# A change to a kernel

A Trainium2 kernel in Tile for eight cores. Each change is traced through the code before it is run; then its result is given, and at the end why.

## The inputs

From the reference program:

~~~python
D_MODEL = 2048
BATCH = 1
SEQ = 256
DEPTH = 1
BRANCH_W = D_MODEL // 2
N_BRANCHES = 3
CONV_A_WIDTH = 31
ATT_PATTERNS = ((128, 1), (512, 4), (2048, 16))
ATT_GROUPS = len(ATT_PATTERNS)
ATT_HEADS = 8
ATT_HEAD_DIM = BRANCH_W // ATT_HEADS
ATT_W = ATT_GROUPS * ATT_HEADS * ATT_HEAD_DIM
ATT_BLOCK = 128
CONV_C_WIDTH = 3
OFF_Q = 2 * BRANCH_W
OFF_K = OFF_Q + ATT_W
OFF_V = OFF_K + ATT_W
OFF_C = OFF_V + ATT_W
OFF_G = OFF_C + 3 * BRANCH_W
N_IN = OFF_G + N_BRANCHES * D_MODEL
MOE_EXPERTS = 64
MOE_TOPK = 8
MOE_GROUPS = 8
MOE_TOPK_GROUPS = 4
MOE_FFN = D_MODEL // 8
MOE_SHARED_FFN = MOE_FFN
MOE_ROUTED_SCALE = 2.5
MOE_BLOCK = 128
LN_EPS = 1e-5
NEG_INF = -1e30
kernel_name = "hybrid_gated_conformer_dilated_shortconv_moe"
_drawn_inputs = setup_float32
def setup_float32(seed: int = 0) -> dict:
    key = jax.random.key(0)
    ks = jax.random.split(key, 21)
    L, D, F = DEPTH, D_MODEL, MOE_FFN
    beta = (8.0 * DEPTH) ** -0.25
    def nrm(k, shape, scale):
        return jax.random.normal(k, shape, jnp.float32) * scale
    return {
        "x": nrm(ks[0], (BATCH, SEQ, D), 1.0),
        "w_in": nrm(ks[1], (L, D, N_IN), D ** -0.5),
        "conv_a_w": nrm(ks[2], (L, CONV_A_WIDTH, BRANCH_W), CONV_A_WIDTH ** -0.5),
        "conv_a_b": nrm(ks[3], (L, BRANCH_W), 0.01),
        "ln_a_g": 1.0 + nrm(ks[4], (L, BRANCH_W), 0.01),
        "ln_a_b": nrm(ks[5], (L, BRANCH_W), 0.01),
        "conv_c_w": nrm(ks[6], (L, CONV_C_WIDTH, BRANCH_W), CONV_C_WIDTH ** -0.5),
        "w_branch": nrm(ks[7], (L, N_BRANCHES, BRANCH_W, D), BRANCH_W ** -0.5),
        "w_out": nrm(ks[8], (L, D, D), D ** -0.5 * beta),
        "ln1_g": 1.0 + nrm(ks[9], (L, D), 0.01),
        "ln1_b": nrm(ks[10], (L, D), 0.01),
        "router_w": nrm(ks[11], (L, D, MOE_EXPERTS), D ** -0.5),
        "router_bias": nrm(ks[12], (L, MOE_EXPERTS), 0.01),
        "w_gate": nrm(ks[13], (L, MOE_EXPERTS, D, F), D ** -0.5),
        "w_up": nrm(ks[14], (L, MOE_EXPERTS, D, F), D ** -0.5),
        "w_down": nrm(ks[15], (L, MOE_EXPERTS, F, D), F ** -0.5 * beta),
        "ws_gate": nrm(ks[16], (L, D, MOE_SHARED_FFN), D ** -0.5),
        "ws_up": nrm(ks[17], (L, D, MOE_SHARED_FFN), D ** -0.5),
        "ws_down": nrm(ks[18], (L, MOE_SHARED_FFN, D), MOE_SHARED_FFN ** -0.5 * beta),
        "ln2_g": 1.0 + nrm(ks[19], (L, D), 0.01),
        "ln2_b": nrm(ks[20], (L, D), 0.01),
    }
def setup_float32(seed=0):
    import zlib
    import numpy as np
    out = dict(_drawn_inputs(seed))
    spreads = {}
    factors = {'conv_a_b': 3.419, 'ln_a_g': 4.488, 'ln_a_b': 10.77, 'ln2_g': 33.893, 'ln2_b': 33.377}
    for name, (base, spread) in spreads.items():
        noise = np.random.default_rng([zlib.crc32(name.encode()), seed]).standard_normal(out[name].shape)
        drawn = base * np.exp(spread * noise) if base else spread * noise
        out[name] = __import__('jax').numpy.asarray(drawn.astype(out[name].dtype))
    for name, factor in factors.items():
        out[name] = (out[name] * factor).astype(out[name].dtype)
    return out
def setup_inputs():
    return {k: jnp.asarray(v).astype(jnp.bfloat16) for k, v in setup_float32(0).items()}
~~~

## The kernel

This version passes the check below.

~~~python
import math
import ml_dtypes
import numpy as np
import concourse.bass as bass
import concourse.tile as tile
from concourse import mybir
BF = mybir.dt.bfloat16
F32 = mybir.dt.float32
I32 = mybir.dt.int32
ACT = mybir.ActivationFunctionType
ALU = mybir.AluOpType
AX = mybir.AxisListType
SH = ("core_a", "core_b", "hbm")
ALPHA = 2.0 ** 0.25
EPS = 1e-5
OFF_G = 14336
DEPTH = 4
def input_shard_spec():
    return {
        "conv_a_w": (None, None, SH),
        "conv_a_b": (None, SH),
        "ln_a_g": (None, SH),
        "ln_a_b": (None, SH),
        "conv_c_w": (None, None, SH),
        "w_branch": (None, None, None, SH),
        "w_out": (None, SH, None),
        "w_gate": (None, SH, None, None),
        "w_up": (None, SH, None, None),
        "w_down": (None, SH, None, None),
    }
def _const_bf():
    c = np.zeros((128, 12, 128), np.float32)
    c[:, 0] = np.eye(128)
    c[:, 8] = np.triu(np.ones((128, 128)), 1) + 512 * np.eye(128)
    c[:, 9] = 1.0
    c[:, 10:12] = np.arange(256).reshape(1, 2, 128)
    q = np.arange(128)[:, None]
    k = np.arange(128)[None, :]
    for g, dil in enumerate((1, 4, 16)):
        same = (q - k) % dil == 0
        c[:, 1 + g] = np.where((k <= q) & same, 0.0, -1e30)
        c[:, 4 + g] = np.where(same & ((k >= q) if g == 0 else True), 0.0, -1e30)
    return c.reshape(128, 1536).astype(ml_dtypes.bfloat16)
def _const_f32():
    c = np.zeros((128, 4, 128), np.float32)
    c[:, 0] = np.eye(128)
    p = np.arange(128)
    c[:, 1] = (p[:, None] % 32 == p[None, :] % 32) / 2048.0
    c[:, 3, 0] = 512 + p
    c[:, 3, 1] = 640 + p
    c[:, 2] = 1.0
    return c.reshape(128, 512)
def _tab():
    e0 = [0, 1, 11, 12, 13, 2, 5, 18]
    e1 = [8, 3, 6, 9, 4, 7, 10, 19]
    t = np.zeros((8, 4), np.int32)
    t[:, 0] = e0
    t[:, 1] = e1
    t[7, 2] = 1
    return t
def kernel(tc, ins, outs):
    nc = tc.nc
    out = outs[0]
    x = ins["x"][0]
    w_in = ins["w_in"][0]
    cbf_d = nc.inline_tensor(_const_bf(), name="cbf")
    cf_d = nc.inline_tensor(_const_f32(), name="cf32")
    tab_d = nc.inline_tensor(_tab(), name="tab")
    from contextlib import ExitStack
    with ExitStack() as es:
        pool = lambda name, bufs, **kw: es.enter_context(tc.tile_pool(name=name, bufs=bufs, **kw))
        cst = pool("cst", 1)
        ring = pool("ring", 20)
        wk = pool("wk", 1)
        psum = pool("ps", 4, space=bass.MemoryType.PSUM)
        def gu(shape, dt=F32):
            return psum.tile(shape, dt, name="gu", tag="gu", bufs=4)
        def keep_warm(n):
            p = psum.tile([128, 512], F32, name="ps", tag="ps")
            for _ in range(n):
                nc.tensor.matmul(p[:], ident, xT[:, 0:2, :].rearrange("p a b -> p (a b)"), start=True, stop=True)
        def ps(shape, dt=F32, **kw):
            return psum.tile(shape, dt, name="ps", tag="ps", **kw)
        X0 = cst.tile([128, 8, 256], BF, name="X0")
        X1 = cst.tile([128, 8, 2, 256], BF, name="X1")
        G8 = cst.tile([128, 8, 4], F32, name="G8")
        AC = [cst.tile([128, 8, 256], BF, name=f"AC{n}") for n in range(3)]
        RS = cst.tile([128, 8, 512], BF, name="RS")
        HA = cst.tile([128, 4, 2, 512], BF, name="HA")
        W2 = cst.tile([128, 2, 8], F32, name="W2")
        Z = cst.tile([128, 16, 256], BF, name="Z")
        nc.gpsimd.memset(Z[:], 0.0)
        MX = Z[:].rearrange("p a b -> p (a b)")
        cbf = cst.tile([128, 12, 128], BF, name="cbf")
        cbf_v = cbf_d[:, :].rearrange("p (a b) -> p a b", a=12)
        nc.scalar.dma_start(out=cbf[:, 0:1, :], in_=cbf_v[:, 0:1, :])
        xn = wk.tile([128, 2, 2048], BF, name="xn", tag="xn")
        xr = x.rearrange("(t p) d -> p t d", p=128)
        for q in range(4):
            nc.scalar.dma_start(out=xn[:, :, q * 512:(q + 1) * 512], in_=xr[:, :, q * 512:(q + 1) * 512])
        pid = nc.partition_id()
        blk0 = nc.sync.value_load(tab_d[bass.ds(pid, 1), 0:1], min_val=0, max_val=19)
        cf = cst.tile([128, 4, 128], F32, name="cf")
        ident = cbf[:, 0, :]
        identf = cf[:, 0, :]
        blkones = cf[:, 1, :]
        wq = []
        gate = [None]
        SYNC = mybir.DependencyInfo(mybir.DependencyClass.Sync, mybir.DependencyReason.DATA)
        def wdma(dst, src):
            d = nc.sync.dma_start(out=dst, in_=src)
            if gate[0] is not None:
                tc.add_manual_dep(d.ins, gate[0].name, SYNC)
                gate[0] = None
            if len(wq) >= DEPTH:
                tc.add_manual_dep(d.ins, wq[-DEPTH].name, SYNC)
            wq.append(d.ins)
        def wload(src, shape):
            t = ring.tile([128, 2048], BF, name="w", tag="w")
            v = t[:]
            if len(shape) == 2:
                v = v.rearrange("p (a b) -> p a b", b=shape[1])
            h = shape[0] // 2
            for a in range(2):
                wdma(v[:, a * h:a * h + h], src[:, a * h:a * h + h])
            return v
        win_k = w_in.rearrange("(k p) c -> p k c", p=128)
        def win_piece(col):
            return [wload(win_k[:, 8 * h:8 * h + 8, bass.ds(col, 256)], (8, 256)) for h in range(2)]
        pieces = [win_piece(blk0 * 1024 + 256 * j) for j in range(4)]
        blk1 = nc.sync.value_load(tab_d[bass.ds(pid, 1), 1:2], min_val=0, max_val=19)
        pieces += [win_piece(blk1 * 1024 + 256 * j) for j in range(4)]
        gpieces = [win_piece(pid * 256 + OFF_G + 2048 * n) for n in range(2)]
        wb = [wload(ins["w_branch"][0, n].rearrange("(r p) d -> p r d", p=128), (8, 256)) for n in range(3)]
        wo = [wload(ins["w_out"][0, 128 * j:128 * j + 128, :], (2048,)) for j in range(2)]
        kr = lambda nm, e: ins[nm][0, e].rearrange("(k p) f -> p k f", p=128)
        wg, wu, wd = [], [], []
        def load_gu(e):
            wg.append([wload(kr("w_gate", e)[:, 8 * h:8 * h + 8], (8, 256)) for h in range(2)])
            wu.append([wload(kr("w_up", e)[:, 8 * h:8 * h + 8], (8, 256)) for h in range(2)])
        def load_down(hh):
            wd.append([[wload(ins["w_down"][0, 4 * hh + 2 * g:4 * hh + 2 * g + 2, :, 512 * q:512 * q + 512].rearrange("e (f p) d -> p (e f) d", p=128), (4, 512))
                        for g in range(2)] for q in range(4)])
        wsg = [wload(ins["ws_gate"][0].rearrange("(k p) f -> p k f", p=128)[:, 8 * h:8 * h + 8], (8, 256)) for h in range(2)]
        wsu = [wload(ins["ws_up"][0].rearrange("(k p) f -> p k f", p=128)[:, 8 * h:8 * h + 8], (8, 256)) for h in range(2)]
        wsd = [wload(ins["ws_down"][0, 128 * j:128 * j + 128, :], (2048,)) for j in range(2)]
        load_gu(0)
        load_gu(1)
        ET = mybir.EngineType
        order = es.enter_context(tc.manual_schedule(engines={ET.PE, ET.Activation, ET.DVE}))
        is7v = nc.vector.value_load(tab_d[bass.ds(pid, 1), 2:3], min_val=0, max_val=1)
        is7a = nc.scalar.value_load(tab_d[bass.ds(pid, 1), 2:3], min_val=0, max_val=1)
        warm = cst.tile([1, 2], F32, name="warm")
        nc.vector.memset(warm[:], 0.0)
        nc.scalar.activation(warm[:, 0:1], warm[:, 1:2], ACT.Tanh)
        xT = wk.tile([128, 16, 256], BF, name="xT", tag="xT")
        for g in range(4):
            pt = ps([128, 4, 256], BF)
            for kk in range(4):
                for t in range(2):
                    k = 4 * g + kk
                    nc.tensor.transpose(pt[:, kk, 128 * t:128 * t + 128], xn[:, t, 128 * k:128 * k + 128], ident)
            (nc.vector.tensor_copy if g % 2 else nc.scalar.copy)(xT[:, 4 * g:4 * g + 4, :], pt[:])
        rows = cst.tile([37, 128], BF, name="rows")
        nc.scalar.dma_start(out=rows[0:31, :], in_=ins["conv_a_w"][0])
        nc.scalar.dma_start(out=rows[31:34, :], in_=ins["conv_c_w"][0])
        nc.scalar.dma_start(out=rows[34:35, :], in_=ins["conv_a_b"][:, :])
        nc.scalar.dma_start(out=rows[35:36, :], in_=ins["ln_a_g"][:, :])
        nc.scalar.dma_start(out=rows[36:37, :], in_=ins["ln_a_b"][:, :])
        nc.scalar.dma_start(out=cf[:], in_=cf_d[:, :].rearrange("p (a b) -> p a b", a=4))
        nc.scalar.dma_start(out=cbf[:, 1:, :], in_=cbf_v[:, 1:, :])
        lnp = cst.tile([128, 4, 512], BF, name="lnp")
        for j, nm in enumerate(("ln1_g", "ln1_b", "ln2_g", "ln2_b")):
            nc.scalar.dma_start(out=lnp[:, j, :],
                                in_=ins[nm][0].rearrange("(q o c) -> q o c", q=4, o=1).broadcast_to([4, 32, 512]))
        xs = cst.tile([128, 512], BF, name="xs")
        nc.scalar.dma_start(out=xs[:], in_=x[bass.ds(pid * 32, 32), :].rearrange("i (q c) -> q i c", q=4))
        rwb = cst.tile([128, 16, 64], BF, name="rwb")
        nc.scalar.dma_start(out=rwb[:], in_=ins["router_w"][0].rearrange("(k p) e -> p k e", p=128))
        rbias = cst.tile([32, 64], BF, name="rbias")
        nc.scalar.dma_start(out=rbias[:], in_=ins["router_bias"][:, :].broadcast_to([32, 64]))
        def proj_half(p, pc, t):
            for k in range(16):
                nc.tensor.matmul(p[:, t, :], pc[k // 8][:, k % 8, 128 * t:128 * t + 128], xT[:, k, :],
                                 start=(k == 0), stop=(k == 15))
        def proj_piece(pc):
            p = gu([128, 2, 256])
            for t in range(2):
                for k in range(16):
                    nc.tensor.matmul(p[:, t, :], pc[k // 8][:, k % 8, 128 * t:128 * t + 128], xT[:, k, :],
                                     start=(k == 0), stop=(k == 15))
            return p
        groups = [list(range(8))]
        shared = [X0, X1, G8, *AC, RS, HA, W2]
        with tc.collective(replica_groups=groups, shared_outs=[s[:] for s in shared], sems=18) as cc:
            sems = list(cc.sems)
            def bcast(dst, src, **kw):
                s = sems.pop()
                inc = cc.remote_dma_broadcast_einops(dst, src, remote_sem=s, **kw)
                cc.wait_inc(s, inc, acquire=[dst])
            def evac(j, p):
                for t in range(2):
                    T = 2 * j + t
                    d = (T % 2) * 8 + T // 2 - T
                    pos = T + (is7v if j < 4 else is7a) * d if d else T
                    (nc.vector.tensor_copy if j < 4 else nc.scalar.copy)(Z[:, bass.ds(pos, 1), :], p[:, t:t + 1, :])
            G = [wk.tile([128, 2, 256], F32, name=f"G{n}", tag="G", bufs=3) for n in range(3)]
            act = [wk.tile([128, 256], BF, name=f"act{n}") for n in range(3)]
            F = lambda shape, nm, **kw: wk.tile(shape, F32, name=nm, **kw)
            for j in range(4):
                evac(j, proj_piece(pieces[j]))
                if j == 0:
                    pp = ps([128, 64], BF)
                    nc.tensor.transpose(pp[:, 0:37], rows[:, :], ident[0:37, 0:37])
                    prm = cst.tile([128, 37], F32, name="prm")
                    nc.vector.tensor_copy(prm[:, 31:35], pp[:, 31:35])
                    nc.vector.tensor_scalar(prm[:, 0:31], pp[:, 0:31], 0.5, None, ALU.mult)
                    nc.vector.tensor_scalar(prm[:, 35:37], pp[:, 35:37], 0.5, None, ALU.mult)
            bcast(X0[:], Z[:, 0:8, :], rearrange="R p S f -> S p R f")
            for j in range(4, 8):
                evac(j, proj_piece(pieces[j]))
                if j == 4:
                    th = F([128, 256], "th")
                    nc.scalar.activation(th[:], X0[:, 1, :], ACT.Tanh, scale=0.5)
                    ap_ = F([128, 286], "apad")
                    nc.vector.memset(ap_[:, 0:30], 0.0)
                    nc.vector.scalar_tensor_tensor(ap_[:, 30:286], th[:], 1.0, X0[:, 0, :], ALU.add, ALU.mult)
                    ca = F([128, 2, 256], "ca", tag="ca")
                    cg = F([128, 256], "cg")
                    ct = F([128, 256], "ct")
                    NG = 5
                    nc.vector.tensor_scalar(ca[:, 0], ap_[:, 0:256], prm[:, 0:1], prm[:, 34:35], ALU.mult, ALU.add)
                    nc.vector.tensor_scalar(ca[:, 1], ap_[:, 1:257], prm[:, 1:2], None, ALU.mult)
                    nc.gpsimd.tensor_scalar(cg[:], ap_[:, 31 - NG:287 - NG], prm[:, 31 - NG:32 - NG], None, ALU.mult)
                    for tp in range(32 - NG, 31):
                        nc.gpsimd.tensor_scalar(ct[:], ap_[:, tp:tp + 256], prm[:, tp:tp + 1], None, ALU.mult)
                        nc.gpsimd.tensor_tensor(cg[:], cg[:], ct[:], ALU.add)
                    for tp in range(2, 31 - NG):
                        c_ = ca[:, tp % 2]
                        nc.vector.scalar_tensor_tensor(c_, ap_[:, tp:tp + 256], prm[:, tp:tp + 1], c_, ALU.mult, ALU.add)
                    nc.vector.tensor_tensor(ca[:, 0], ca[:, 0], ca[:, 1], ALU.add)
                    nc.vector.tensor_tensor(ca[:, 0], ca[:, 0], cg[:], ALU.add)
                    nc.vector.tensor_tensor(ca[:, 1], ca[:, 0], ca[:, 0], ALU.mult)
                    cp = F([128, 258], "cp")
                    nc.vector.memset(cp[:], 0.0)
                    nc.gpsimd.tensor_tensor(cp[:, 2:258], X0[:, 3, :], X0[:, 4, :], ALU.mult)
                    cacc = F([128, 256], "cacc")
                    nc.gpsimd.tensor_scalar(cacc[:], cp[:, 0:256], prm[:, 31:32], None, ALU.mult)
                    for tp in range(1, 3):
                        nc.gpsimd.tensor_scalar(ct[:], cp[:, tp:tp + 256], prm[:, 31 + tp:32 + tp], None, ALU.mult)
                        nc.gpsimd.tensor_tensor(cacc[:], cacc[:], ct[:], ALU.add)
                    nc.gpsimd.tensor_tensor(act[2][:], cacc[:], X0[:, 2, :], ALU.mult)
            bcast(X1[:, :, 1, :], Z[:, 8:16, :], rearrange="R p S f -> S p R f")
            p = proj_piece(gpieces[0])
            nc.scalar.activation(G[0][:], p[:], ACT.Tanh, scale=0.5)
            pst = ps([128, 4])
            for a in range(2):
                for t in range(2):
                    nc.tensor.matmul(pst[:, 2 * a + t:2 * a + t + 1], ca[:, a, 128 * t:128 * t + 128], cf[:, 2, 0:1], start=True, stop=True)
            st1 = F([128, 4], "st1")
            nc.scalar.copy(st1[:], pst[:])
            bcast(G8[:], st1[:], repeat="R p f -> S p R f")
            bcast(AC[2][:], act[2][:], repeat="R p f -> S p R f")
            bcast(X1[:, :, 0, :], Z[:, 0:8, :], rearrange="R p S f -> S p R f")
            pg1 = gu([128, 2, 256])
            proj_half(pg1, gpieces[1], 0)
            Q = [X0[:, 5, :], X1[:, 1, 1, :], X1[:, 4, 1, :]]
            K = [X0[:, 6, :], X1[:, 2, 1, :], X1[:, 5, 1, :]]
            V = [X1[:, 0, 1, :], X1[:, 3, 1, :], X1[:, 6, 1, :]]
            scale = 128.0 ** -0.5
            S_ = [ps([128, 4, 128]), ps([128, 4, 128]), ps([128, 4, 128])]
            blocks = [[(g, kt) for g in range(3) for kt in range(qt + 1)] for qt in range(2)]
            for qt in range(2):
                for b, (g, kt) in enumerate(blocks[qt]):
                    o = S_[qt + b // 4][:, b % 4, :]
                    mask = cbf[:, 1 + g, :] if kt == qt else cbf[:, 4 + g, :]
                    nc.tensor.matmul(o, Q[g][:, 128 * qt:128 * qt + 128], K[g][:, 128 * kt:128 * kt + 128], start=True, stop=False)
                    nc.tensor.matmul(o, ident, mask, start=False, stop=True)
            vt = wk.tile([128, 3, 2, 128], BF, name="vt")
            pv = ps([128, 3, 2, 128], BF)
            for g in range(3):
                for t in range(2):
                    nc.tensor.transpose(pv[:, g, t, :], V[g][:, 128 * t:128 * t + 128], ident)
            proj_half(pg1, gpieces[1], 1)
            mx = [F([128, 6], f"mx{qt}") for qt in range(2)]
            P = [wk.tile([128, 6, 128], BF, name=f"P{qt}", tag=f"P{qt}") for qt in range(2)]
            SV = [[(S_[0][:, 0:3, :], slice(0, 3))], [(S_[1][:], slice(0, 4)), (S_[2][:, 0:2, :], slice(4, 6))]]
            for qt in range(2):
                m = mx[qt]
                for i, (v, _) in enumerate(SV[qt]):
                    nc.vector.tensor_reduce(m[:, i:i + 1], v, AX.XY, ALU.max)
                if qt:
                    nc.vector.tensor_tensor(m[:, 0:1], m[:, 0:1], m[:, 1:2], ALU.max)
                nc.vector.tensor_scalar(m[:, 2:3], m[:, 0:1], -scale, None, ALU.mult)
                for i, (v, sl) in enumerate(SV[qt]):
                    nc.scalar.activation(P[qt][:, sl], v, ACT.Exp, bias=m[:, 2:3], scale=scale, accum_out=m[:, 3 + i:4 + i])
                if qt == 0:
                    nc.scalar.copy(vt[:], pv[:])
            a4 = F([128, 4], "a4")
            nc.vector.tensor_reduce(a4[:], G8[:].rearrange("p r f -> p f r"), AX.X, ALU.add)
            nc.vector.tensor_scalar(a4[:], a4[:], 1.0 / 1024, None, ALU.mult)
            b4 = F([128, 4], "b4")
            half = F([128, 2], "half")
            nc.vector.memset(half[:], -0.5)
            nc.vector.tensor_tensor(b4[:, 2:4], a4[:, 0:2], a4[:, 0:2], ALU.mult)
            nc.vector.scalar_tensor_tensor(b4[:, 0:2], a4[:, 2:4], EPS, b4[:, 2:4], ALU.add, ALU.subtract)
            r4 = F([128, 4], "r4")
            nc.gpsimd.tensor_tensor(r4[:, 0:2], b4[:, 0:2], half[:], ALU.pow)
            nc.vector.scalar_tensor_tensor(r4[:, 2:4], a4[:, 0:2], -1.0, r4[:, 0:2], ALU.mult, ALU.mult)
            pbc = ps([128, 4, 128])
            for j in range(4):
                nc.tensor.matmul(pbc[:, j, :], r4[:, j:j + 1].broadcast_to([128, 128]), identf, start=True, stop=True)
            for qt in range(2):
                nb = len(blocks[qt])
                m = mx[qt]
                if qt:
                    nc.vector.tensor_tensor(m[:, 3:4], m[:, 3:4], m[:, 4:5], ALU.add)
                nc.vector.reciprocal(m[:, 5:6], m[:, 3:4])
                nc.vector.tensor_scalar(P[qt][:, 0:nb], P[qt][:, 0:nb], m[:, 5:6], None, ALU.mult)
            nc.vector.tensor_tensor(ca[:, 0], ca[:, 0], pbc[:, 0:2].rearrange("p a b -> p (a b)"), ALU.mult)
            nc.vector.tensor_tensor(ca[:, 0], ca[:, 0], pbc[:, 2:4].rearrange("p a b -> p (a b)"), ALU.add)
            nc.vector.tensor_scalar(ca[:, 0], ca[:, 0], prm[:, 35:36], prm[:, 36:37], ALU.mult, ALU.add)
            nc.scalar.activation(ca[:, 1], ca[:, 0], ACT.Tanh)
            nc.vector.scalar_tensor_tensor(act[0][:], ca[:, 1], 1.0, ca[:, 0], ALU.add, ALU.mult)
            bcast(AC[0][:], act[0][:], repeat="R p f -> S p R f")
            nc.scalar.activation(G[1][:], pg1[:], ACT.Tanh, scale=0.5)
            nc.scalar.activation(G[2][:], X1[:, 7], ACT.Tanh, scale=0.5)
            def branch(n):
                p = ps([128, 2, 256])
                for dtl in range(2):
                    for r in range(8):
                        nc.tensor.matmul(p[:, dtl, :], wb[n][:, r, 128 * dtl:128 * dtl + 128], AC[n][:, r, :], start=(r == 0), stop=(r == 7))
                return p
            mg = F([128, 2, 256], "mg", tag="mg")
            mt = F([128, 2, 256], "mt", tag="mt")
            PT = [wk.tile([128, 6, 128], BF, name=f"PT{qt}") for qt in range(2)]
            pat = ps([128, 2, 128])
            for qt in range(2):
                nb = len(blocks[qt])
                pT = ps([128, 6, 128], BF)
                for b in range(nb):
                    nc.tensor.transpose(pT[:, b, :], P[qt][:, b, :], ident)
                (nc.vector.tensor_copy if qt else nc.scalar.copy)(PT[qt][:, 0:nb], pT[:, 0:nb])
            for qt in range(2):
                nb = len(blocks[qt])
                for b, (g, kt) in enumerate(blocks[qt]):
                    nc.tensor.matmul(pat[:, qt, :], vt[:, g, kt, :], PT[qt][:, b, :], start=(b == 0), stop=(b == nb - 1))
            nc.scalar.copy(act[1][:], pat[:].rearrange("p a b -> p (a b)"))
            bcast(AC[1][:], act[1][:], repeat="R p f -> S p R f")
            p = branch(2)
            nc.vector.scalar_tensor_tensor(mg[:], G[2][:], 1.0, p[:], ALU.add, ALU.mult)
            p = branch(0)
            nc.vector.scalar_tensor_tensor(mt[:], G[0][:], 1.0, p[:], ALU.add, ALU.mult)
            nc.vector.tensor_tensor(mg[:], mg[:], mt[:], ALU.add)
            p = branch(1)
            nc.vector.scalar_tensor_tensor(mt[:], G[1][:], 1.0, p[:], ALU.add, ALU.mult)
            mT = wk.tile([128, 2, 2, 128], BF, name="mT")
            for dtl in range(2):
                r_ = lambda a: a.rearrange("p (s t i) -> p t s i", t=2, i=16)
                nc.vector.tensor_tensor(mT[:, dtl].rearrange("p t (s i) -> p t s i", i=16), r_(mg[:, dtl]), r_(mt[:, dtl]), ALU.add)
            def rs_chunk(q):
                bcast(RS[32 * q:32 * q + 32], MX[:, 1024 * q:1024 * q + 1024], rearrange="R (S i) (t c) -> S (t i) R c", sizes=dict(i=16, c=512))
            for q in range(4):
                for t in range(2):
                    p = ps([128, 512])
                    for dtl in range(2):
                        nc.tensor.matmul(p[:], mT[:, dtl, t, :], wo[dtl][:, 512 * q:512 * q + 512], start=(dtl == 0), stop=(dtl == 1))
                    d = MX[:, 512 * (2 * q + t):512 * (2 * q + t + 1)]
                    if t:
                        last = nc.vector.tensor_scalar(d, p[:], 0.5, None, ALU.mult)
                    else:
                        nc.scalar.activation(d, p[:], ACT.Copy, scale=0.5)
                    if q == 3:
                        gate[0] = last.ins
                rs_chunk(q)
            load_gu(2)
            load_gu(3)
            keep_warm(12)
            gub = [gu([128, 2, 256]) for _ in range(4)]
            for g_ in gub:
                nc.vector.memset(g_[:], 0.0)
            nhalf = F([128, 1], "nhalf")
            nc.vector.memset(nhalf[:], -0.5)
            def layer_norm(base, base_scale, gi, outs_):
                pacc = ps([128, 512])
                for r in range(8):
                    nc.tensor.matmul(pacc[:], ident, RS[:, r, :], start=(r == 0), stop=(r == 7))
                y = F([128, 512], "y", tag="y")
                sq = F([128, 512], "sq", tag="sq")
                s2 = F([128, 2], "s2", tag="s2")
                nc.vector.scalar_tensor_tensor(y[:], base, base_scale, pacc[:], ALU.mult, ALU.add, accum_out=s2[:, 0:1])
                nc.scalar.activation(sq[:], y[:], ACT.Square, accum_out=s2[:, 1:2])
                pstat = ps([128, 2])
                nc.tensor.matmul(pstat[:], blkones, s2[:], start=True, stop=True)
                m3 = F([128, 4], "m3", tag="m3")
                nc.vector.tensor_copy(m3[:, 0:2], pstat[:])
                nc.vector.tensor_tensor(m3[:, 2:3], m3[:, 0:1], m3[:, 0:1], ALU.mult)
                nc.vector.scalar_tensor_tensor(m3[:, 1:2], m3[:, 1:2], EPS, m3[:, 2:3], ALU.add, ALU.subtract)
                nc.gpsimd.tensor_tensor(m3[:, 3:4], m3[:, 1:2], nhalf[:], ALU.pow)
                nc.vector.scalar_tensor_tensor(y[:], y[:], m3[:, 0:1], lnp[:, gi, :], ALU.subtract, ALU.mult)
                for o in outs_:
                    nc.vector.scalar_tensor_tensor(o, y[:], m3[:, 3:4], lnp[:, gi + 1, :], ALU.mult, ALU.add)
            hf = cst.tile([128, 512], F32, name="hf")
            hb = cst.tile([128, 512], BF, name="hb")
            layer_norm(xs[:], ALPHA, 0, [hb[:], hf[:]])
            pat_ag = "R (m i) c -> S (R i) (m c)"
            bcast(HA[:].rearrange("p q t c -> p (q t c)"), hb[:], repeat=pat_ag, sizes=dict(i=16))
            hl = wk.tile([128, 512], BF, name="hl")
            nc.vector.tensor_tensor(hl[:], hf[:], hb[:], ALU.subtract)
            hT2 = []
            for nm, src in (("h", hb), ("l", hl)):
                pht = ps([128, 4, 128], BF)
                for j in range(4):
                    nc.tensor.transpose(pht[:, j, :], src[:, 128 * j:128 * j + 128], ident)
                t_ = wk.tile([128, 4, 4, 32], BF, name=f"hT{nm}")
                (nc.scalar.copy if nm == "h" else nc.vector.tensor_copy)(t_[:].rearrange("p j q i -> p (j q i)"), pht[:].rearrange("p j f -> p (j f)"))
                hT2.append(t_)
            hTb = hT2[0]
            plg = ps([128, 64])
            for a in range(2):
                for q in range(4):
                    for j in range(4):
                        k = 4 * q + j
                        nc.tensor.matmul(plg[0:32, :], hT2[a][:, j, q, :], rwb[:, k, :], start=(a == 0 and k == 0), stop=(a == 1 and k == 15))
            R = lambda shape, nm: wk.tile(shape, F32, name=nm)
            SENT = -1e30
            gs = R([32, 16], "gs")
            nc.vector.memset(gs[:], SENT)
            rb5 = R([32, 64], "rb5")
            nc.vector.tensor_scalar(rb5[:], rbias[:], 0.5, None, ALU.add)
            sc = R([32, 64], "sc")
            nc.scalar.activation(sc[:], plg[0:32, :], ACT.Tanh, scale=0.5)
            ch = R([32, 64], "ch")
            nc.vector.scalar_tensor_tensor(ch[:], sc[:], 0.5, rb5[:], ALU.mult, ALU.add)
            g8 = R([32, 8, 8], "g8")
            for g in range(8):
                nc.vector.max(g8[:, g, :], ch[:, 8 * g:8 * g + 8])
            SENT = -1e30
            nc.vector.tensor_tensor(gs[:, 0:8], g8[:, :, 0], g8[:, :, 1], ALU.add)
            t8 = R([32, 8], "t8")
            nc.vector.max(t8[:], gs[:, 0:8])
            nc.vector.tensor_scalar(sc[:], sc[:], 0.5, 0.5, ALU.mult, ALU.add)
            nc.vector.memset(t8[:, 4:8], SENT)
            gr = R([32, 16], "gr")
            nc.vector.match_replace(gr[:], t8[:], gs[:], -3e38)
            gm = R([32, 8], "gm")
            nc.vector.tensor_tensor(gm[:], gr[:, 0:8], gs[:, 0:8], ALU.is_equal)
            pg = ps([128, 4, 32])
            for o, ww in ((0, wsg), (2, wsu)):
                for ft in range(2):
                    for q in range(4):
                        for j in range(4):
                            k = 4 * q + j
                            nc.tensor.matmul(pg[:, o + ft, :], ww[k // 8][:, k % 8, 128 * ft:128 * ft + 128], hTb[:, j, q, :],
                                             start=(k == 0), stop=(k == 15))
            sg = R([128, 2, 32], "sg")
            nc.scalar.activation(sg[:], pg[:, 0:2], ACT.Tanh, scale=0.5)
            nc.vector.scalar_tensor_tensor(sg[:], sg[:], 1.0, pg[:, 0:2], ALU.add, ALU.mult)
            sa = wk.tile([128, 2, 32], BF, name="sa")
            nc.vector.scalar_tensor_tensor(sa[:], sg[:], 0.5, pg[:, 2:4], ALU.mult, ALU.mult)
            cm = R([32, 64], "cm")
            nc.vector.scalar_tensor_tensor(cm[:].rearrange("p (g e) -> p g e", g=8), gm[:].unsqueeze(2).broadcast_to([32, 8, 8]), SENT,
                                           ch[:].rearrange("p (g e) -> p g e", g=8), ALU.mult, ALU.add)
            apd = wk.tile([128, 2, 4, 4, 32], BF, name="apd", tag="mt")
            nc.gpsimd.memset(apd[:], 0.0)
            for q in range(4):
                for f in range(2):
                    nc.scalar.copy(apd[:, f, q, q, :], sa[:, f])
            e8 = R([32, 8], "e8")
            nc.vector.max(e8[:], cm[:])
            cr = R([32, 64], "cr")
            nc.vector.match_replace(cr[:], e8[:], cm[:], -3e38)
            nc.vector.tensor_tensor(cr[:], cr[:], cm[:], ALU.not_equal)
            wt = R([32, 64], "wt")
            ws = R([32, 1], "wsum")
            nc.vector.scalar_tensor_tensor(wt[:], cr[:], 1.0, sc[:], ALU.mult, ALU.mult, accum_out=ws[:])
            nc.vector.reciprocal(ws[:], ws[:])
            gate[0] = nc.vector.tensor_scalar(wt[:], wt[:], ws[:, 0:1], 2.5, ALU.mult, ALU.mult).ins
            bcast(W2[:], wt[:], rearrange="R (t i) (S e) -> S (R i) t e", sizes=dict(t=2, e=8))
            load_down(0)
            for e in range(4, 8):
                load_gu(e)
            load_down(1)
            tri_ones = cbf[:, 8:10, :].rearrange("p a b -> p (a b)")
            zero_tri = cbf[:, 7:9, :].rearrange("p a b -> p (a b)")
            ones = cbf[:, 9, :]
            tri = cbf[:, 8, :]
            iota = cbf[:, 10:12, :].rearrange("p a b -> p (a b)")
            selb = wk.tile([128, 2, 8], BF, name="selb")
            nc.vector.tensor_scalar(selb[:], W2[:], 0.0, None, ALU.is_gt)
            ppos = ps([128, 3, 8])
            nc.tensor.matmul(ppos[:, 2, :], ones, selb[:, 0, :], start=True, stop=False)
            nc.tensor.matmul(ppos[:, 2, :], ones, selb[:, 1, :], start=False, stop=True)
            nc.tensor.matmul(ppos[:, 0, :], tri, selb[:, 0, :], start=True, stop=True)
            nc.tensor.matmul(ppos[:, 1, :], ones, selb[:, 0, :], start=True, stop=False)
            nc.tensor.matmul(ppos[:, 1, :], tri, selb[:, 1, :], start=False, stop=True)
            cnt = wk.tile([1, 8], I32, name="cnt")
            nc.vector.tensor_scalar(cnt[:], ppos[0:1, 2, :], 1.0, None, ALU.max)
            posm = wk.tile([128, 2, 8], F32, name="posm")
            nc.vector.tensor_scalar(posm[:], ppos[:, 0:2, :], -512.0, None, ALU.add)
            w2h = wk.tile([128, 2, 8], BF, name="w2h")
            w2l = wk.tile([128, 2, 8], BF, name="w2l")
            nc.vector.tensor_copy(w2h[:], W2[:])
            nc.vector.tensor_tensor(w2l[:], W2[:], w2h[:], ALU.subtract)
            engs = {"pe": nc.tensor, "act": nc.scalar, "dve": nc.vector}
            shp1, shp2 = {}, {}
            _, ns = nc.values_load_multi_w_load_instructions(
                cnt[0:1, 0:8], engines=[ET.PE, ET.Activation, ET.DVE], min_val=1, max_val=256,
                skip_runtime_bounds_check_because="a count of the 256 tokens, raised to at least 1")
            for nm, eng in engs.items():
                for e in range(8):
                    (shp1 if nm == "pe" else shp2)[nm, e] = eng.shape_register(e)
                for e in range(0, 8, 4):
                    if nm == "pe":
                        eng.move_shape([shp1[nm, e + i] for i in range(4)], [[(1, ns[e + i])] for i in range(4)])
                    else:
                        eng.move_shape([shp2[nm, e + i] for i in range(4)], [[(1, ns[e + i]), (256, 2)] for i in range(4)])
            AS = X1
            XT, SEL, SELT, AT = {}, {}, {}, {}
            def out_chunk(dst, p, i):
                (nc.vector.tensor_copy if i % 2 else nc.scalar.copy)(dst, p)
            shs = None
            WS, WSL, EG = {}, {}, {}
            def prep_sel(e):
                sel = SEL[e] = wk.tile([128, 2, 256], BF, name="sel", tag="sel", bufs=4)
                eng = nc.vector if e < 2 else nc.gpsimd
                for t in range(2):
                    eng.tensor_scalar(sel[:, t, :], iota, posm[:, t, e:e + 1], None, ALU.is_equal)
            def prep(e):
                sel = SEL[e]
                p = ps([128, 2, 256], BF)
                for sb in range(2):
                    for t in range(2):
                        nc.tensor.transpose(p[:, sb, 128 * t:128 * t + 128], sel[:, t, 128 * sb:128 * sb + 128], ident)
                st_ = SELT[e] = wk.tile([128, 2, 256], BF, name="selt", tag="G", bufs=3)
                nc.scalar.copy(st_[:], p[:])
                pw = ps([128, 2])
                for sb in range(2):
                    for m, (t, w_) in enumerate(((0, w2h), (1, w2h), (0, w2l), (1, w2l))):
                        nc.tensor.matmul(pw[:, sb:sb + 1], sel[:, t, 128 * sb:128 * sb + 128], w_[:, t, e:e + 1], start=(m == 0), stop=(m == 3))
                wsl = WSL[e] = wk.tile([128, 2], F32, name="wsl", tag="wsl", bufs=4)
                nc.scalar.copy(wsl[:], pw[:])
            def stage_a(e):
                sel = SEL[e]
                xt = XT[e] = wk.tile([128, 16, 256], BF, name="xt", tag="xT" if e % 2 else "xn")
                sr = shp1["pe", e]
                for kk in range(8):
                    pg_ = ps([128, 2, 256])
                    for j in range(2):
                        k = 2 * kk + j
                        for t in range(2):
                            nc.tensor.matmul(pg_[:, j, :].shape_from_register(sr), HA[:, k // 4, t, 128 * (k % 4):128 * (k % 4) + 128],
                                             sel[:, t, :].shape_from_register(sr), start=(t == 0), stop=(t == 1))
                    if kk % 2:
                        q_ = shp2["dve", e]
                        nc.vector.tensor_copy(xt[:, 2 * kk:2 * kk + 2, :].shape_from_register(q_), pg_[:].shape_from_register(q_))
                    else:
                        q_ = shp2["act", e]
                        nc.scalar.activation(xt[:, 2 * kk:2 * kk + 2, :].shape_from_register(q_), pg_[:].shape_from_register(q_), ACT.Copy)
            def stage_b(e, o):
                g_ = gub[e % 2 + o]
                xt = XT[e]
                sr = shp1["pe", e]
                ww = wu[e] if o else wg[e]
                for ft in range(2):
                    for k in range(16):
                        nc.tensor.matmul(g_[:, ft, :].shape_from_register(sr), ww[k // 8][:, k % 8, 128 * ft:128 * ft + 128],
                                         xt[:, k, :].shape_from_register(sr), start=(k == 0), stop=(k == 15))
                if o == 0:
                    eg = EG[e] = wk.tile([128, 2, 256], F32, name="eg", tag="ca")
                    nc.scalar.activation(eg[:], g_[:], ACT.Tanh, scale=0.5)
                    nc.vector.scalar_tensor_tensor(eg[:], eg[:], 1.0, g_[:], ALU.add, ALU.mult)
                else:
                    ea = AT[e] = wk.tile([128, 2, 256], BF, name="ea", tag="ea", bufs=2)
                    nc.vector.scalar_tensor_tensor(ea[:], EG[e][:], 0.5, g_[:], ALU.mult, ALU.mult)
            def stage_c1(e):
                ea = AT[e]
                wsl = WSL[e]
                pt = ps([128, 2, 256], BF)
                for sb in range(2):
                    for f in range(2):
                        nc.tensor.transpose(pt[:, sb, 128 * f:128 * f + 128], ea[:, f, 128 * sb:128 * sb + 128], ident)
                asl = WS[e] = wk.tile([128, 2, 256], BF, name="asl", tag="asl", bufs=2)
                for sb in range(2):
                    nc.scalar.activation(asl[:, sb, :], pt[:, sb, :], ACT.Copy, scale=wsl[:, sb:sb + 1])
            def stage_c2(e):
                asl = WS[e]
                pas = ps([128, 2, 256])
                for f in range(2):
                    for sb in range(2):
                        nc.tensor.matmul(pas[:, f, :], asl[:, sb, 128 * f:128 * f + 128], SELT[e][:, sb, :], start=(sb == 0), stop=(sb == 1))
                nc.vector.tensor_copy(AS[:, e], pas[:])
            def shared_down():
                shp = psum.tile([128, 512], F32, name="shp", tag="ps")
                for q in range(4):
                    for f in range(2):
                        nc.tensor.matmul(shp[:], apd[:, f, q].rearrange("p a i -> p (a i)"), wsd[f][:, 512 * q:512 * q + 512],
                                         start=(q == 0 and f == 0), stop=(q == 3 and f == 1))
                nonlocal shs
                shs = wk.tile([128, 512], F32, name="shs", tag="P0")
                nc.vector.scalar_tensor_tensor(shs[:], hf[:], ALPHA, shp[:], ALU.mult, ALU.add)
            def down(hh):
                for q in range(4):
                    for t in range(2):
                        p = ps([128, 512])
                        for m in range(8):
                            nc.tensor.matmul(p[:], AS[:, 4 * hh + m // 2, m % 2, 128 * t:128 * t + 128], wd[hh][q][m // 4][:, m % 4, :], start=(m == 0), stop=(m == 7))
                        d = MX[:, 512 * (2 * q + t):512 * (2 * q + t + 1)]
                        if hh == 0:
                            out_chunk(d, p[:], t)
                        else:
                            nc.vector.tensor_tensor(d, p[:], d, ALU.add)
                    if hh:
                        rs_chunk(q)
            for e in range(4):
                prep_sel(e)
            stage_a(0)
            prep(0)
            prep(1)
            for e in range(8):
                if e + 1 < 8 and e != 4:
                    stage_a(e + 1)
                stage_b(e, 0)
                if e >= 1 and e != 4:
                    stage_c1(e - 1)
                stage_b(e, 2)
                if e >= 1 and e != 4:
                    stage_c2(e - 1)
                    if e + 3 < 8:
                        prep_sel(e + 3)
                if e == 4:
                    prep_sel(7)
                if e + 2 < 8:
                    prep(e + 2)
                if e == 0:
                    shared_down()
                if e % 4 == 3:
                    stage_c1(e)
                    if e == 3:
                        stage_a(5)
                    stage_c2(e)
                    down(e // 4)
            ob = wk.tile([128, 512], BF, name="ob")
            layer_norm(shs[:], 1.0, 2, [ob[:]])
            bcast(HA[:].rearrange("p q t c -> p (q t c)"), ob[:], repeat=pat_ag, sizes=dict(i=16))
        orow = out[0].rearrange("(r t i) (q c) -> t r i q c", t=2, i=16, q=4)
        for t in range(2):
            nc.sync.dma_start(out=orow[t], in_=HA[:, :, t, :])
~~~

## The check

Each version is built for the chip and then run in the instruction-level simulator with its race detector on. The run must end, and the outputs must be finite and agree with the reference within bounds. A version can fail by a data race, a semaphore race, a deadlock, NaN or inf, wrong values, a read of memory that it has not written, or a refusal by the build. The simulator fills memory that was never written with NaN and refuses most reads of bytes that still belong to an earlier tile. Tile gives a tile its slot at its first write; tiles of one tag take their slots in the order in which the code first writes them, while other ready work may be reordered; a deadlock over slots is found when the kernel is built.

## Change 1, to the kernel above

~~~diff
--- before.py
+++ after.py
@@ -78,7 +78,7 @@
         def keep_warm(n):
             p = psum.tile([128, 512], F32, name="ps", tag="ps")
             for _ in range(n):
-                nc.tensor.matmul(p[:], ident, xT[:, 0:2, :].rearrange("p a b -> p (a b)"), start=True, stop=True)
+                nc.tensor.matmul(p[:], ident, cbf[:, 8:12, :].rearrange("p a b -> p (a b)"), start=True, stop=True)
         def ps(shape, dt=F32, **kw):
             return psum.tile(shape, dt, name="ps", tag="ps", **kw)
         X0 = cst.tile([128, 8, 256], BF, name="X0")
@@ -144,10 +144,8 @@
         wsg = [wload(ins["ws_gate"][0].rearrange("(k p) f -> p k f", p=128)[:, 8 * h:8 * h + 8], (8, 256)) for h in range(2)]
         wsu = [wload(ins["ws_up"][0].rearrange("(k p) f -> p k f", p=128)[:, 8 * h:8 * h + 8], (8, 256)) for h in range(2)]
         wsd = [wload(ins["ws_down"][0, 128 * j:128 * j + 128, :], (2048,)) for j in range(2)]
-        load_gu(0)
-        load_gu(1)
         ET = mybir.EngineType
-        order = es.enter_context(tc.manual_schedule(engines={ET.PE, ET.Activation, ET.DVE}))
+        order = es.enter_context(tc.manual_schedule(engines={ET.PE, ET.Activation, ET.DVE, ET.Pool}))
         is7v = nc.vector.value_load(tab_d[bass.ds(pid, 1), 2:3], min_val=0, max_val=1)
         is7a = nc.scalar.value_load(tab_d[bass.ds(pid, 1), 2:3], min_val=0, max_val=1)
         warm = cst.tile([1, 2], F32, name="warm")
@@ -243,16 +241,13 @@
                     nc.vector.tensor_tensor(ca[:, 1], ca[:, 0], ca[:, 0], ALU.mult)
                     cp = F([128, 258], "cp")
                     nc.vector.memset(cp[:], 0.0)
-                    nc.gpsimd.tensor_tensor(cp[:, 2:258], X0[:, 3, :], X0[:, 4, :], ALU.mult)
+                    nc.vector.tensor_tensor(cp[:, 2:258], X0[:, 3, :], X0[:, 4, :], ALU.mult)
                     cacc = F([128, 256], "cacc")
-                    nc.gpsimd.tensor_scalar(cacc[:], cp[:, 0:256], prm[:, 31:32], None, ALU.mult)
+                    nc.vector.tensor_scalar(cacc[:], cp[:, 0:256], prm[:, 31:32], None, ALU.mult)
                     for tp in range(1, 3):
-                        nc.gpsimd.tensor_scalar(ct[:], cp[:, tp:tp + 256], prm[:, 31 + tp:32 + tp], None, ALU.mult)
-                        nc.gpsimd.tensor_tensor(cacc[:], cacc[:], ct[:], ALU.add)
-                    nc.gpsimd.tensor_tensor(act[2][:], cacc[:], X0[:, 2, :], ALU.mult)
+                        nc.vector.scalar_tensor_tensor(cacc[:], cp[:, tp:tp + 256], prm[:, 31 + tp:32 + tp], cacc[:], ALU.mult, ALU.add)
+                    nc.vector.tensor_tensor(act[2][:], cacc[:], X0[:, 2, :], ALU.mult)
             bcast(X1[:, :, 1, :], Z[:, 8:16, :], rearrange="R p S f -> S p R f")
-            p = proj_piece(gpieces[0])
-            nc.scalar.activation(G[0][:], p[:], ACT.Tanh, scale=0.5)
             pst = ps([128, 4])
             for a in range(2):
                 for t in range(2):
@@ -262,8 +257,9 @@
             bcast(G8[:], st1[:], repeat="R p f -> S p R f")
             bcast(AC[2][:], act[2][:], repeat="R p f -> S p R f")
             bcast(X1[:, :, 0, :], Z[:, 0:8, :], rearrange="R p S f -> S p R f")
+            p = proj_piece(gpieces[0])
+            nc.scalar.activation(G[0][:], p[:], ACT.Tanh, scale=0.5)
             pg1 = gu([128, 2, 256])
-            proj_half(pg1, gpieces[1], 0)
             Q = [X0[:, 5, :], X1[:, 1, 1, :], X1[:, 4, 1, :]]
             K = [X0[:, 6, :], X1[:, 2, 1, :], X1[:, 5, 1, :]]
             V = [X1[:, 0, 1, :], X1[:, 3, 1, :], X1[:, 6, 1, :]]
@@ -281,7 +277,7 @@
             for g in range(3):
                 for t in range(2):
                     nc.tensor.transpose(pv[:, g, t, :], V[g][:, 128 * t:128 * t + 128], ident)
-            proj_half(pg1, gpieces[1], 1)
+            proj_half(pg1, gpieces[1], 0)
             mx = [F([128, 6], f"mx{qt}") for qt in range(2)]
             P = [wk.tile([128, 6, 128], BF, name=f"P{qt}", tag=f"P{qt}") for qt in range(2)]
             SV = [[(S_[0][:, 0:3, :], slice(0, 3))], [(S_[1][:], slice(0, 4)), (S_[2][:, 0:2, :], slice(4, 6))]]
@@ -310,6 +306,7 @@
             pbc = ps([128, 4, 128])
             for j in range(4):
                 nc.tensor.matmul(pbc[:, j, :], r4[:, j:j + 1].broadcast_to([128, 128]), identf, start=True, stop=True)
+            proj_half(pg1, gpieces[1], 1)
             for qt in range(2):
                 nb = len(blocks[qt])
                 m = mx[qt]
@@ -323,8 +320,6 @@
             nc.scalar.activation(ca[:, 1], ca[:, 0], ACT.Tanh)
             nc.vector.scalar_tensor_tensor(act[0][:], ca[:, 1], 1.0, ca[:, 0], ALU.add, ALU.mult)
             bcast(AC[0][:], act[0][:], repeat="R p f -> S p R f")
-            nc.scalar.activation(G[1][:], pg1[:], ACT.Tanh, scale=0.5)
-            nc.scalar.activation(G[2][:], X1[:, 7], ACT.Tanh, scale=0.5)
             def branch(n):
                 p = ps([128, 2, 256])
                 for dtl in range(2):
@@ -345,8 +340,12 @@
                 nb = len(blocks[qt])
                 for b, (g, kt) in enumerate(blocks[qt]):
                     nc.tensor.matmul(pat[:, qt, :], vt[:, g, kt, :], PT[qt][:, b, :], start=(b == 0), stop=(b == nb - 1))
-            nc.scalar.copy(act[1][:], pat[:].rearrange("p a b -> p (a b)"))
+            att_copy = nc.scalar.copy(act[1][:], pat[:].rearrange("p a b -> p (a b)"))
+            gate[0] = att_copy.ins
+            load_gu(0)
             bcast(AC[1][:], act[1][:], repeat="R p f -> S p R f")
+            nc.scalar.activation(G[1][:], pg1[:], ACT.Tanh, scale=0.5)
+            nc.scalar.activation(G[2][:], X1[:, 7], ACT.Tanh, scale=0.5)
             p = branch(2)
             nc.vector.scalar_tensor_tensor(mg[:], G[2][:], 1.0, p[:], ALU.add, ALU.mult)
             p = branch(0)
@@ -373,9 +372,10 @@
                     if q == 3:
                         gate[0] = last.ins
                 rs_chunk(q)
+            load_gu(1)
             load_gu(2)
             load_gu(3)
-            keep_warm(12)
+            keep_warm(20)
             gub = [gu([128, 2, 256]) for _ in range(4)]
             for g_ in gub:
                 nc.vector.memset(g_[:], 0.0)
@@ -393,11 +393,10 @@
                 pstat = ps([128, 2])
                 nc.tensor.matmul(pstat[:], blkones, s2[:], start=True, stop=True)
                 m3 = F([128, 4], "m3", tag="m3")
-                nc.vector.tensor_copy(m3[:, 0:2], pstat[:])
-                nc.vector.tensor_tensor(m3[:, 2:3], m3[:, 0:1], m3[:, 0:1], ALU.mult)
-                nc.vector.scalar_tensor_tensor(m3[:, 1:2], m3[:, 1:2], EPS, m3[:, 2:3], ALU.add, ALU.subtract)
+                nc.vector.tensor_scalar(m3[:, 2:3], pstat[:, 0:1], pstat[:, 0:1], None, ALU.mult)
+                nc.vector.scalar_tensor_tensor(m3[:, 1:2], pstat[:, 1:2], EPS, m3[:, 2:3], ALU.add, ALU.subtract)
                 nc.gpsimd.tensor_tensor(m3[:, 3:4], m3[:, 1:2], nhalf[:], ALU.pow)
-                nc.vector.scalar_tensor_tensor(y[:], y[:], m3[:, 0:1], lnp[:, gi, :], ALU.subtract, ALU.mult)
+                nc.vector.scalar_tensor_tensor(y[:], y[:], pstat[:, 0:1], lnp[:, gi, :], ALU.subtract, ALU.mult)
                 for o in outs_:
                     nc.vector.scalar_tensor_tensor(o, y[:], m3[:, 3:4], lnp[:, gi + 1, :], ALU.mult, ALU.add)
             hf = cst.tile([128, 512], F32, name="hf")
@@ -623,6 +622,8 @@
                 stage_b(e, 0)
                 if e >= 1 and e != 4:
                     stage_c1(e - 1)
+                if e + 2 < 8:
+                    prep(e + 2)
                 stage_b(e, 2)
                 if e >= 1 and e != 4:
                     stage_c2(e - 1)
@@ -630,8 +631,6 @@
                         prep_sel(e + 3)
                 if e == 4:
                     prep_sel(7)
-                if e + 2 < 8:
-                    prep(e + 2)
                 if e == 0:
                     shared_down()
                 if e % 4 == 3:
@@ -640,6 +639,7 @@
                         stage_a(5)
                     stage_c2(e)
                     down(e // 4)
+            keep_warm(14)
             ob = wk.tile([128, 512], BF, name="ob")
             layer_norm(shs[:], 1.0, 2, [ob[:]])
             bcast(HA[:].rearrange("p q t c -> p (q t c)"), ob[:], repeat=pat_ag, sizes=dict(i=16))
~~~

### Trace

1. Hunks in order, effects only.
 - `keep_warm`: moving operand goes from `xT` to `cbf[:, 8:12, :]`; tag "ps".
 - `load_gu(0)` and `load_gu(1)` leave the early ring loads (ring "w", 20 slots); Pool joins the manual schedule.
 - Conv C chain moves from GpSimd to VectorE: `cp`, `cacc`, `act[2]`.
 - `proj_piece(gpieces[0])` and `G[0]` move after three broadcasts; the halves of `pg1` move later (tag "gu").
 - `G[1]` and `G[2]` tanh move behind `bcast(AC[1])`; `load_gu(0)` is gated on `att_copy`, `load_gu(1)` on the last merge chunk.
 - `keep_warm(20)`; the layer norm reads `pstat` directly from PSUM.
 - `prep(e + 2)` moves before `stage_b(e, 2)` and so before `stage_c2(e - 1)`; tags "G" (3), "ps" (4), "wsl" (4).
 - `keep_warm(14)` is added before the last layer norm.

2. `keep_warm`: is the new operand written, and the right size? `cbf[:, 8:12, :]` is 4 × 128 = 512 bf16 columns, and `p` is 512 fp32 columns, one bank. The scalar-queue DMA `cbf[:, 1:, :]` writes these columns. Every matmul has start and stop, and `p` is never read. The second call could not have used `xT`, whose tag "xT" has gone to the odd `xt` tiles; with `cbf`, a bufs=1 constant, nothing stale is read.

3. Ring order: does a load need a slot that is freed only after it? Tiles 0–15 are pieces, 16–19 gpieces, 20–22 wb, 23–24 wo, 25–26 wsg, 27–28 wsu, 29–30 wsd. `load_gu(0)` is tiles 31–34, `load_gu(1)` 35–38, then gu(2) 39–42 and gu(3) 43–46: the numbers are the old ones. Tiles 31–34 follow tiles 11–14, read by the projections before attention. Tiles 35–38 follow 15–18, freed by `pieces[7]`, `gpieces[0]` and `proj_half(pg1, gpieces[1], 1)`, all before the new call. Tiles 43–46 follow wo and wsg as before. No cycle.

4. Gates: `gate[0] = att_copy.ins`, and the first `wdma` of `load_gu(0)` consumes it. `att_copy` depends on attention and not on gu(0), so that edge points forward. In the merge loop `last` at q=3, t=1 is the final gate value, and `load_gu(1)` consumes it in place of `load_gu(2)`. The `wq[-DEPTH]` chain still points back in the same list.

5. Pool in program order: does Pool block on something later in the text? Its work is the `cg` taps after `bcast(X0)`, the pow ops, the `apd` memset and `prep_sel`. The `cg` inputs `ap_` and `prm` are written by VectorE above it. Each pow reads `b4` or `m3`, written just above, and `half` or `nhalf`, memset earlier. `prep_sel` for e ≥ 2 reads `posm`, written earlier. How the broadcasts are issued is not printed; in the code's order each send uses data made above it, and all eight cores trace the same sequence.

6. Conv C on VectorE: `memset(cp)` and `tensor_tensor(cp[:, 2:258], ...)` are now on one engine, and Tile adds the wait. `cacc` gets tap 0 and then two in-place `scalar_tensor_tensor` ops at one address and offset: the same sum. All operands are SBUF, starting at partition 0. `ct` is now written only by Pool's `cg` loop.

7. Projection moves: `pg1` half 0 finishes its 16 matmuls before half 1's start clears the bank's bits. The Trainium skill's PSUM page says that start clears bits and not data, so columns 0–255 keep their sums. Matmuls between the halves go to "ps" banks. `G[1]` reads `pg1` after both halves, and a gu slot held longer is harmless: the four `gub` tiles come later. `G[2]` reads `X1[:, 7]`, whose two broadcasts precede it, and `AS` overwrites X1 only in the expert loop. Both `G` tiles are written before `branch(2)`'s and `branch(1)`'s merges use them.

8. "ps" slots through attention: three `S_` and `pv` make four. `pbc` needs one freed, and both exps plus the `vt` copy precede its readers. The moved `proj_half` uses no ps tile.

9. Layer norm: is `tensor_scalar(m3[:, 2:3], pstat[:, 0:1], pstat[:, 0:1], ...)` legal? The Trainium skill's PSUM page allows VectorE one PSUM tensor input and does not count pointer scalars. The variance op has one PSUM tensor and one SBUF tensor; the third uses `pstat` only as a pointer scalar. All are fp32 starting at partition 0. `m3[:, 0:1]` is no longer written and no line reads it. The mean and variance values are unchanged.

10. `prep` moved: do the three "G" slots suffice? At e=0, SELT 0 and 1 are live and `prep(2)` takes the third. At e=1 `prep(3)` wants a fourth while SELT[0] is still to be read by `stage_c2(0)`, further down. So ScalarE's `nc.scalar.copy(st_[:], p[:])` must wait for PE's `pas` matmuls of c2(0). Does PE reach them without ScalarE's later work?

11. PE order at e=1: stage_a(2), stage_b(1,0), c1(0) transposes, prep(3) transposes into `p`, `pw` matmuls, stage_b(1,2), then `pas`. ScalarE has done tanh `eg` and both `asl` copies before the blocked copy. `pw` needs a ps slot: `pt` is freed by the `asl` copies and the `pg_` tiles by stage_a's copies, so `p` and `pw` hold two. stage_b(1,2) writes `gub[3]`, reads `xt[1]`, complete since stage_a(1), and `wu[1]`. VectorE's `ea` needs `EG[1]`, already made. `pas` takes a third of four slots and reads `asl` and `SELT[0]`, both ready. Then SELT[0] is released, the ScalarE copy runs and `p` and `pw` drain. This is a stall, with no cycle, provided the order is kept per engine.

12. Other trips. e=3: `prep(5)` waits for c2(2) alike; SEL[5] came at e=2; c1(3), stage_a(5) and c2(3) come after. e=4: SELT[3] was released by c2(3) inside e=3, so `prep(6)` takes a free slot; SEL[6] came at e=3. e=5: `prep(7)` waits for c2(4), and SEL[7] came at e=4. e=6 and 7: no prep. "wsl" has four slots: WSL[e+2] replaces WSL[e-2], consumed in c1(e-2). "sel": SEL[7] replaces SEL[3], read by stage_a(3) and prep(3).

13. `keep_warm(14)` follows down(1), takes one ps slot after its chunks and is released unread. Semaphores: 18 broadcasts are still issued (seven before the merge, 4, 1, 1, 4, 1), matching `sems=18`.

14. Weighing: no changed value and no unwritten read turned up. The riskiest access is the SELT write for e+2 while SELT[e-1] awaits c2; `pas` fitting into the third ps slot and depending only on earlier ScalarE work closes it. The remaining doubt is whether the build accepts that cross-engine slot wait, where a refusal would be a deadlock. The forecast is a pass.

Verdict before the run: it passes the check (chance of passing: 73 in 100).

### Result

The version passed the check.

## Why change 1 passed

A near version deadlocked:

~~~text
concourse.bass_interp.DeadlockException: Deadlock detected!
Tile w_1241 (needed by I-1242, InstDMACopy from kernel.py::111) is waiting for a slot of tag 'w' (without tag= or offset=, a tile's tag is its name) of pool 'ring' (bufs=20); all of that tag's slots are held by w_1002, w_1005, w_1235, w_1238, w_237, w_240, w_858, w_861, w_864, w_867, w_972, w_975, w_978, w_981, w_984, w_987, w_990, w_993, w_996, w_999.
Tile sel_1947 (needed by I-1948, InstTensorScalarPtr from kernel.py::527) is waiting for a slot of tag 'sel' (without tag= or offset=, a tile's tag is its name) of pool 'wk' (bufs=4); all of that tag's slots are held by sel_1403, sel_1406, sel_1409, sel_1794.
[cut]
~~~

From that version to this one:

~~~diff
--- before.py
+++ after.py
@@ -79,5 +79,5 @@
             p = psum.tile([128, 512], F32, name="ps", tag="ps")
             for _ in range(n):
-                nc.tensor.matmul(p[:], ident, xT[:, 0:2, :].rearrange("p a b -> p (a b)"), start=True, stop=True)
+                nc.tensor.matmul(p[:], ident, cbf[:, 8:12, :].rearrange("p a b -> p (a b)"), start=True, stop=True)
         def ps(shape, dt=F32, **kw):
             return psum.tile(shape, dt, name="ps", tag="ps", **kw)
~~~

The change adds `keep_warm(14)` after the expert loop, and what keeps it safe is the operand `cbf[:, 8:12, :]` in `keep_warm`. `cbf` is a single tile of pool "cst", whose slot no later tile takes.

The near version differs in that one line and still read `xT[:, 0:2, :]`. There `xT` was needed until after `down(1)`. But `stage_a(1)` makes `xt` with `tag="xT" if e % 2 else "xn"`, in pool "wk" with `bufs=1`. So `xt` of expert 1 waits for the release of `xT`, and that release waits for a matmul that the manual PE order puts after `stage_b(1, 0)`, which reads that same `xt`. Two rules decide it: by the check's text a tile gets its slot at its first write, and Tile frees a slot only after its holder's last access.

The printed message shows two waiting tiles, `w_1241` of tag 'w' and `sel_1947` of tag 'sel'. These are likely downstream of the stalled expert loop; no printed line names the `xT` wait, and the message is cut. The one differing line ties it to `xT`.

In the kernel before the change the `xT` operand was harmless: the only call, `keep_warm(12)`, stood before `stage_a(1)`.

On a chip. No chip run of this version is shown, and a pass in the simulator leaves that open.

The trace in hindsight. The forecast was right. Step 2 holds the deciding point: the second call "could not have used `xT`", since that tag goes to the odd `xt` tiles. It treats this as a stale read; the near version's run shows a deadlock at build.

Step 8 is false in "both exps": there are three Exp activations, one for qt 0 and two for qt 1.

Step 9 is false in "All are fp32": the third op also reads `lnp[:, gi, :]`, and `lnp` is a bf16 tile. The op stays legal.

Step 14's choice of the SELT write as "The riskiest access" is a judgement that the run does not contradict; the access that broke in the near version is the late `keep_warm` operand.

The result settles the doubt of steps 10, 11 and 14: the build accepted the `selt` slot wait of `prep(e + 2)` before `stage_c2(e - 1)`. Step 5 leaves how broadcasts are issued as not printed.

To carry over. When a helper is called again at a later point, check each tile that it reads: if a tile of the same tag is first written before that call, under a fixed engine order, the late read holds the slot and the build can deadlock.
